# A change to a kernel

A Trainium2 kernel in raw Bass. Each change is traced through the code before it is run; then its result is given, and at the end why.

## The inputs

From the reference program:

~~~python
D_MODEL = 1024
BATCH = 1
SEQ = 256
DEPTH = 1
CHUNK = 64
N_ATTN_HEADS = 8
HEAD_DIM = 64
ATTN_WIDTH = N_ATTN_HEADS * HEAD_DIM
CONV_GROUPS = 8
CONV_WIDTH_CH = 512
CONV_K = 3
Q_BLOCK = 128
FFN_HIDDEN = int(math.ceil(8 * D_MODEL / 3 / 256) * 256)
RMS_EPS = 1e-6
_COLS = [ATTN_WIDTH, ATTN_WIDTH, ATTN_WIDTH, N_ATTN_HEADS,
         CONV_WIDTH_CH, CONV_WIDTH_CH, CONV_WIDTH_CH,
         D_MODEL, D_MODEL]
IN_COLS = sum(_COLS)
_SPLITS = list(np.cumsum(_COLS)[:-1])
MEM_LEN = 256
RET_HEADS = 4
RET_HEAD_DIM = 128
RET_WIDTH = RET_HEADS * RET_HEAD_DIM
DIFF_HEADS = 4
DIFF_HALF_DIM = 64
DIFF_V_DIM = 2 * DIFF_HALF_DIM
DIFF_WIDTH = DIFF_HEADS * DIFF_V_DIM
MIX_WIDTH = RET_WIDTH + DIFF_WIDTH
IN_COLS_2 = 4 * RET_WIDTH + 3 * DIFF_WIDTH
MEM_HEADS = 4
MEM_HEAD_DIM = D_MODEL // MEM_HEADS
D_FF = 2816
CHUNK_2 = 128
EPS = 1e-6
NEG_BIG = -1e30
_drawn_inputs = setup_inputs
def setup_inputs(seed=0):
    out = dict(first_inputs(seed))
    for name, value in second_inputs(seed + 1).items():
        if name != "x":
            out[name + "_2"] = value
    return out
def setup_inputs(seed=0):
    import zlib
    import numpy as np
    out = dict(_drawn_inputs(seed))
    spreads = {}
    factors = {'norm_ffn1_2': 8.0,
     'norm_mix_2': 4.164,
     'ret_norm_2': 8.0,
     'diff_q_norm_2': 8.0,
     'diff_k_norm_2': 8.0,
     'diff_norm_2': 64.0,
     'norm_mem_q_2': 8.0,
     'norm_mem_kv_2': 8.0,
     'mem_q_norm_2': 8.0,
     'mem_k_norm_2': 8.0,
     'norm_ffn2_2': 26.08,
     'norm_out_2': 8.384}
    for name, (base, spread) in spreads.items():
        noise = np.random.default_rng([zlib.crc32(name.encode()), seed]).standard_normal(out[name].shape)
        drawn = base * np.exp(spread * noise) if base else spread * noise
        out[name] = __import__('jax').numpy.asarray(drawn.astype(out[name].dtype))
    for name, factor in factors.items():
        out[name] = (out[name] * factor).astype(out[name].dtype)
    return out
~~~

## The kernel

This version passes the check below. Parts that the changes do not touch are left out, as marked.

~~~python
from contextlib import ExitStack
import concourse.bass as bass
from concourse import mybir
F32 = mybir.dt.float32
F32R = mybir.dt.float32r
ALU = mybir.AluOpType
ACT = mybir.ActivationFunctionType
AX = mybir.AxisListType.X
P = 128
T = 256
D = 1024
KD = D // P
HID = 2816
PAIRS = HID // (2 * P)
CH = 2048
RING = 3
EPS = 1e-6
LAM_INIT = 0.2
Q, K, V, GB, GC, HC, GATE_C, GATE_A = 0, 2, 4, 6, 8, 10, 12, 16
BR0, BR1, OUT1, MEMK = 20, 22, 24, 28
FFN = [32, 67, 128]
MEMV = [65, 100]
DQ, DK, DV, RQ, RK, RV, RG = 102, 104, 106, 108, 110, 112, 114
OUT2, MEMQ, OUTM = 116, 120, 124
CHUNKS = 161
FFN_CHUNKS = 3 * PAIRS
# ... lines 27 to 45 left out
S_FFN0, S_FFN1, S_MIX2, S_MEMQ, S_FFN2, S_OUT = range(6)
LAST = [OUT1 + 4, FFN[0] + FFN_CHUNKS, FFN[1] + FFN_CHUNKS, OUT2 + 4, OUTM + 4, FFN[2] + FFN_CHUNKS]
BY_TOKENS = [0, 2, 1, 3]
N_X0, N_MEM, N_POST0, N_FFN0, N_POST1, N_FFN1, N_MIX2, N_MEMQ, N_FFN2, N_OUT = range(10)
# ... lines 50 to 58 left out
def build(nc, a, out):
    with ExitStack() as ctx:
        def sb(name, shape, dt=F32):
            return ctx.enter_context(nc.sbuf_tensor(name, shape, dt))
        def sem(name):
            return ctx.enter_context(nc.semaphore(name))
# ... lines 65 to 67 left out
        x_n = sb("x_n", [P, 2, D])
# ... lines 69 to 80 left out
        norms = sb("norms", [P, 100])
# ... lines 82 to 104 left out
        gain_rows = k_T[:, :, :].rearrange("p a b -> p (a b)")
        m_n = gate[:, 8:16, :].rearrange("p a b -> p (a b)").rearrange("p (t d) -> p t d", t=2)
# ... lines 107 to 140 left out
        raw_q = gate[:, 8:16, :].rearrange("p a b -> p (a b)").rearrange("p (t n) -> p t n", t=2)
        p_memT = L0[:, :, :].rearrange("p a b -> p (a b)").rearrange("p (h k q) -> p h k q", h=2, k=2)
        ident = const[:, C_ID:C_ID + P]
        ones = const[:, C_ONE:C_ONE + P]
        halves = const[:, C_HALVES:C_HALVES + P]
        tri = const[:, C_TRI:C_TRI + T]
        causal = const[:, C_CAUSAL:C_CAUSAL + T]
# ... lines 148 to 153 stand in the diff
        diff_eps, diffk_eps = small[:, 80:82], small[:, 82:84]
        diff_f, diffk_f = small[:, 84:100], small[:, 100:116]
        do_f, do_eps = small[:, 116:124], small[:, 140:148]
        ro_mean, ro_f = small[:, 124:132], small[:, 132:140]
        q_sq = [h_sq, h_std]
        scratch = [sq_out[:, :], *(x[:, :, :].rearrange("p a b -> p (a b)") for x in (h_sq, h_std))]
        nmax, psum_, prec = small[:, 8:24], small[:, 24:40], small[:, 40:56]
        lam, lam_e, lam_p = small[:, 1:2], small[:, 2:4], small[:, 4:6]
        up_banks, gate_banks = (ctx.enter_context(nc.psum_tensor(n, [P, 2, 512], F32)) for n in ("up_banks", "gate_banks"))
        bank = [x[:, i, :] for x in (up_banks, gate_banks) for i in range(2)]
        bank += [ctx.enter_context(nc.psum_tensor(f"bank{i}", [P, 512], F32))[:, :] for i in range(4, 8)]
        pair = [b.rearrange("p (a t) -> p a t", a=2) for b in bank]
        quad = [b.rearrange("p (a t) -> p a t", a=4) for b in bank]
        UP, SUM, AUX, ACC = 0, 2, 3, 4
        gate_halves, up_halves = (x[:, :, :].rearrange("p m (s t) -> p m t s", s=2) for x in (gate_banks, up_banks))
        SCORES, TURN, VALUES = (ACC, ACC + 1, UP, UP + 1), (ACC + 2, SUM, SUM, UP), (ACC + 3, AUX, AUX, UP + 1)
# ... lines 170 to 176 stand in the diff
        gain_landed, gain_turned, gain_done = sem("gain_landed"), sem("gain_turned"), sem("gain_done")
        wf_landed, mem_landed, table_landed = sem("wf_landed"), sem("mem_landed"), sem("table_landed")
        landed = [sem(f"landed{i}") for i in range(RING)]
        half_landed, half_hi_done, half_lo_done = sem("half_landed"), sem("half_hi_done"), sem("half_lo_done")
        idle_ready = sem("idle_ready")
        hi_done, lo_done, used = sem("hi_done"), sem("lo_done"), sem("used")
        tokens_done, block_done = sem("tokens_done"), sem("block_done")
        up_free, up_free_act, scaled_done = sem("up_free"), sem("up_free_act"), sem("scaled_done")
        ssq_done, ms_done, std_done, r_done = sem("ssq_done"), sem("ms_done"), sem("std_done"), sem("r_done")
        diag_done, rows_done, rs_done = sem("diag_done"), sem("rows_done"), sem("rs_done")
        acc_done, acc_squared, m_gained = sem("acc_done"), sem("acc_squared"), sem("m_gained")
# ... lines 188 to 190 left out
        x_turned, x_done = sem("x_turned"), sem("x_done")
# ... lines 192 to 213 left out
        gate_read, gate_scaled, up_read, silu_scaled = sem("gate_read"), sem("gate_scaled"), sem("up_read"), sem("silu_scaled")
# ... lines 215 to 221 left out
        rows_landed, stored = sem("rows_landed"), sem("stored")
        nat_done = [sem(f"nat_done{i}") for i in range(2)]
        block = ctx.enter_context(nc.Block())
        w_in, w_in2 = a["w_in"][0], a["w_in_2"][0]
        def wait_read(engine, c):
            key = (c, 1) if c in BLOCKS else c
            engine.wait_ge(up_free_act if key in BY_ACT else up_free, FREED[key])
        def wait_scaled(engine, c):
            engine.wait_ge(scaled_done, BLOCKS.index(c) + 1)
        def token_result(engine, c, t):
            if t == 0:
                engine.wait_ge(tokens_done, TOKEN_PAIRS.index(c) + 1)
            else:
                engine.wait_ge(used, c + 2)
            return bank[UP + BANK[c + t]]
        def quarter(engine, n, q):
            if q < 3:
                engine.wait_ge(acc_done, 3 * n + q + 1)
            else:
                engine.wait_ge(used, LAST[n])
            return bank[ACC + q]
        def of_x(x, q):
            return x[:, q % 2, 512 * (q // 2):512 * (q // 2) + 512]
        def parameters(engine):
            engine.wait_ge(zeroed, 3)
            def rows(r, n, src, cols=P, at=0):
                engine.dma_start(par_rows[r:r + n, at:at + cols], src).then_inc(par_landed, 16)
# ... lines 249 to 257 left out
                rows(r, 1, a[name], 64, 0)
                rows(r, 1, a[name], 64, 64)
            for r, at, name in ((LAMQ, 0, "lambda_q1_2"), (LAMQ, 64, "lambda_q2_2"),
                                (LAMK, 0, "lambda_k1_2"), (LAMK, 64, "lambda_k2_2")):
                rows(r, 1, a[name], 64, at)
            for at in range(0, P, 32):
                rows(BF, 1, a["b_f"], 8, at)
# ... lines 265 to 270 stand in the diff
                return c % RING
            def free(c):
                if isinstance(c, int) and c < RING:
                    return
                sp.wait_ge(lo_done, c - RING + 1)
            def whole(c, w, col, place):
                free(c)
                sp.dma_start(stage[:, place, :].rearrange("p (k n) -> p k n", k=KD),
                             w.rearrange("(k p) n -> p k n", p=P)[:, :, bass.ds(col, 2 * P)]
                             ).then_inc(landed[place], 16)
            def rows(c, w, r, n, col, width, place):
                free(c)
                sp.dma_start(stage[:, place, :].rearrange("p (k n) -> p k n", k=n),
# ... lines 284 to 288 left out
            def norm_rows(name):
                sp.dma_start(gain_rows[:, :], a[name][0:1, :].to_broadcast([P, D])).then_inc(rows_landed, 16)
# ... lines 291 to 293 left out
            def feed_forward(base, w_g, g_col, w_u, u_col, w_d):
                whole(base, w_g, g_col, slot(base))
                whole(base + 1, w_u, u_col, slot(base + 1))
                with sp.Fori(0, PAIRS - 2) as t:
                    c = base + 2 + t * 3
                    whole(c, w_g, t * 256 + (g_col + 256), slot(base + 2))
                    rows(c + 1, w_d, t * 256, 2, 0, D, slot(base + 3))
# ... lines 301 to 306 left out
            for half in range(2):
                cols = slice(512 * half, 512 * half + 512)
                for t in range(2):
                    sp.dma_start(x_n[:, t, cols], a["x"][0, t * P:t * P + P, cols]).then_inc(x_landed[half], 16)
            wholes(Q + 1, w_in, 256, 1)
            sp.dma_start(const[:, P:C_END], a["consts"][:, P:C_END]).then_inc(const_landed, 16)
            wholes(K, w_in, 256 * 2, 1)
            sp.dma_start(wf[:, :, :], w_in.rearrange("(k p) n -> p k n", p=P)[:, :, 1536:1544]).then_inc(wf_landed, 16)
# ... lines 315 to 325 left out
            sp.wait_ge(pv_done, 4)
            norm_rows("norm_mix_post")
            for j in range(4):
                rows(OUT1 + j, a["w_out"][0], 256 * j, 2, 0, D, slot(OUT1 + j))
            token_pair(MEMK, a["mem_w_kv_2"][0], 0)
            token_pair(MEMK + 2, a["mem_w_kv_2"][0], 512)
            sp.wait_ge(m_gained, 4)
            norm_rows("norm_ffn_post")
            feed_forward(FFN[0], a["w_gate_up"][0], 0, a["w_gate_up"][0], HID, a["w_down"][0])
            token_pair(MEMV[0], a["mem_w_kv_2"][0], D)
            feed_forward(FFN[1], a["ffn1_w1_2"][0], 0, a["ffn1_w3_2"][0], 0, a["ffn1_w2_2"][0])
            token_pair(MEMV[1], a["mem_w_kv_2"][0], D + 512)
# ... lines 338 to 342 left out
            for j in range(4):
                rows(OUT2 + j, a["w_out_2"][0], (512 + 256 * j) % D, 2, 0, D, slot(OUT2 + j))
            for p in range(2):
                token_pair(MEMQ + 2 * p, a["mem_w_q_2"][0], 512 * p)
            for j in range(4):
                rows(OUTM + j, a["mem_w_o_2"][0], 256 * j, 2, 0, D, slot(OUTM + j))
            sp.wait_ge(m_gained, 8)
            sp.wait_ge(pv_done, 6)
            norm_rows("norm_out_2")
            feed_forward(FFN[2], a["ffn2_w1_2"][0], 0, a["ffn2_w3_2"][0], 0, a["ffn2_w2_2"][0])
            for j in range(2):
# ... lines 354 to 361 stand in the diff
                pe.matmul(dst, w, x, start=first, stop=False, skip_group_check=not group)
                pe.matmul(dst, w, lo_x, start=False, stop=False, skip_group_check=not group)
                return pe.matmul(dst, lo_w, x, start=False, stop=last, skip_group_check=not group)
            def up_bank(c):
                pe.wait_ge(lo_done, c + 1)
                up_bank_free(c)
            def up_bank_free(c):
                if c in AFTER_FFN:
                    pe.wait_ge(up_read, PAIRS * AFTER_FFN[c] + PAIRS)
                elif isinstance(BEFORE[c], tuple):
                    pe.wait_ge(up_free, FREED[BEFORE[c]])
                elif BEFORE[c] is not None:
                    wait_read(pe, BEFORE[c])
            def first_product():
                wh, wl = (w[:, 0, :].rearrange("p (k n) -> p k n", k=KD) for w in (w_hi, w_lo))
                dst = pair[UP + BANK[Q]]
                for half, (high_ready, low_ready) in enumerate(((half_hi_done, half_lo_done), (hi_done, lo_done))):
                    pe.wait_ge(high_ready, 1)
                    for k in range(4 * half, 4 * half + 4):
# ... lines 381 to 383 left out
                        for m in range(2):
                            w = wh[:, k, m * P:m * P + P]
# ... lines 386 to 388 left out
                    for k in range(4 * half, 4 * half + 4):
                        for m in range(2):
                            mm = pe.matmul(dst[:, m, :], wl[:, k, m * P:m * P + P], act_hi[:, k, :], start=False, stop=k == KD - 1,
                                           skip_group_check=True)
                mm.then_inc(used, 1)
            def up_high_first(c, between=None):
                wh, wl = (w[:, c % RING, :].rearrange("p (k n) -> p k n", k=KD) for w in (w_hi, w_lo))
# ... lines 396 to 410 left out
                mm.then_inc(used, 1)
            def up_product(dst, place, hi, lo, ready=None, base=0):
                wh = w_hi[:, place, :].rearrange("p (k n) -> p k n", k=KD)
                wl = w_lo[:, place, :].rearrange("p (k n) -> p k n", k=KD)
# ... lines 415 to 425 left out
                mm.then_inc(used, 1)
            def up_blocks(c):
                pe.wait_ge(lo_done, c + 1)
                wh = w_hi[:, c % RING, :].rearrange("p (k n) -> p k n", k=KD)
                wl = w_lo[:, c % RING, :].rearrange("p (k n) -> p k n", k=KD)
# ... lines 431 to 445 left out
                mm.then_inc(used, 1)
# ... lines 447 to 452 left out
            def up_tok(c, hi, lo, half, ready=None, base=0, after_group=None):
                cc = c + half
                pe.wait_ge(lo_done, cc + 1)
                wh = w_hi[:, cc % RING, :].rearrange("p (k n) -> p k n", k=4)
                wl = w_lo[:, cc % RING, :].rearrange("p (k n) -> p k n", k=4)
# ... lines 458 to 471 left out
                mm.then_inc(used, 1)
# ... lines 473 to 480 left out
            def turn_x(n, h):
                for p in (2 * h, 2 * h + 1):
                    for t in range(2):
                        pe.wait_ge(x_done, 4 * n + 2 * h + max(t, p % 2) + 1)
                        for m in range(2):
                            d0 = (2 * p + m) * P
                            mm = pe.transpose(pair[ACC + p][:, m, t * P:t * P + P], x_n[:, t, d0:d0 + P], ident)
# ... lines 488 to 491 left out
            def logits(g, first, bias):
# ... lines 493 to 496 left out
                for j in (b, b + 1):
                    for i in range(2):
                        own = slice(64 * i, 64 * i + 64)
                        mm = pe.matmul(pair[ACC + b + i][:, j - b, 0:nk], q_T[own, j, qt * P:qt * P + P],
                                       k_T[own, j, 0:nk], start=True, stop=not bias)
                    if bias:
                        for i in range(2):
                            own = slice(64 * i, 64 * i + 64)
                            mm = pe.matmul(pair[ACC + b + i][:, j - b, 0:nk], sel_r[own, 2 * j + i, :],
                                           negc[own, 0:nk], start=False, stop=True)
                mm.then_inc(lg_done, 2)
            def down(c, hid_hi, hid_lo, first, done=None, cleared=None, cleared_before=0, between=None):
                pe.wait_ge(lo_done, c + 1)
                wh = w_hi[:, c % RING, :].rearrange("p (k n) -> p k n", k=2)
                wl = w_lo[:, c % RING, :].rearrange("p (k n) -> p k n", k=2)
                down_product(wh, wl, hid_hi, hid_lo, first, done, cleared, cleared_before, between)
            def down_product(wh, wl, hid_hi, hid_lo, first, done=None, cleared=None, cleared_before=0, between=None, order=range(4)):
                for q in order:
                    if cleared is not None:
                        pe.wait_ge(cleared, cleared_before + q + 1)
# ... lines 517 to 522 stand in the diff
                    if done is not None and q < 3:
                        mm.then_inc(done, 1)
                mm.then_inc(used, 1)
            def ffn_chunk(c, f, i, first, place):
                pe.wait_ge(ffn_lo_done, i + (f * PAIRS + 1))
                pe.wait_ge(lo_done, c + 1)
                hid_hi, hid_lo = (last_hi, last_lo) if first == "last" else (ffn_hi, ffn_lo)
                wh = w_hi[:, place, :].rearrange("p (k n) -> p k n", k=2)
                wl = w_lo[:, place, :].rearrange("p (k n) -> p k n", k=2)
                down_product(wh, wl, hid_hi, hid_lo, first == "first", acc_done if first == "last" else None,
                             k_done if f == 0 and first == "first" else None,
                             order=BY_TOKENS if f == 2 and first == "last" else range(4))
            def halves_product(banks, place, ready=None, base=0, between=None):
                wh = w_hi[:, place, :].rearrange("p (k n) -> p k n", k=KD)
                wl = w_lo[:, place, :].rearrange("p (k n) -> p k n", k=KD)
                def high(m, k):
                    return pe.matmul(banks[:, m, :], wh[:, k, m * P:m * P + P],
                                     act_both[:, k, :, :].rearrange("p s t -> p (s t)"),
                                     start=k == 0, stop=False, skip_group_check=True)
                def low(m, k):
                    return pe.matmul(banks[:, m, T:2 * T], wl[:, k, m * P:m * P + P], act_both[:, k, 0, :],
                                     start=False, stop=k == KD - 1, skip_group_check=True)
                if ready is None:
# ... lines 546 to 559 left out
                mm.then_inc(used, 1)
            def feed_forward(f, prep, norm, banks_before, extra=None, between=None):
# ... lines 562 to 571 left out
                def body(t, first):
                    c = base + 2 + t * 3
                    pe.wait_ge(lo_done, c + 1)
                    pe.wait_ge(gate_read, t + (n + 1))
# ... lines 576 to 589 left out
                pe.wait_ge(gate_read, n + PAIRS - 1)
                halves_product(gate_banks, (last - 3) % RING)
                pe.wait_ge(lo_done, last - 1)
                pe.wait_ge(up_read, n + PAIRS - 1)
# ... lines 594 to 596 left out
                pe.wait_ge(gate_read, n + PAIRS)
# ... lines 598 to 602 left out
            pe.transpose(bank[SUM][:, 0:KD], first_rows[:, :], ident[0:KD, 0:KD]).then_inc(gain_turned, 1)
# ... lines 604 to 624 left out
            pe.transpose(bank[SUM][:, 0:P], par_rows[:, :], ident).then_inc(par_turned, 1)
# ... lines 626 to 633 left out
            pe.matmul(bank[SUM][:, 0:2], ones, lam_p, start=True, stop=True).then_inc(lam_done, 1)
# ... lines 635 to 689 left out
            def branch(j):
# ... lines 691 to 693 left out
                wh = w_hi[:, c % RING, :].rearrange("p (k n) -> p k n", k=4)
                wl = w_lo[:, c % RING, :].rearrange("p (k n) -> p k n", k=4)
                for t in range(2):
                    if j >= 2:
                        pe.wait_ge(br_free, 2 * (j - 2) + t + 1)
                    ts = slice(t * P, t * P + P)
# ... lines 700 to 705 left out
                mm.then_inc(used, 1)
# ... lines 707 to 924 left out
        def _(act):
            copy, table_exp = ACT.Copy, ACT.Exp
            def hi(c):
                place = c % RING
                act.wait_ge(landed[place], 16 * (c // RING + 1))
                if c >= RING:
                    act.wait_ge(used, c - RING + 1)
                act.activation(w_hi[:, place, :], stage[:, place, :], copy).then_inc(hi_done, 1)
            def hi_in_loop(t, first):
                place = first % RING
                act.wait_ge(landed[place], t * 16 + 16 * (first // RING + 1))
                act.wait_ge(used, t * 3 + (first - RING + 1))
                act.activation(w_hi[:, place, :], stage[:, place, :], copy).then_inc(hi_done, 1)
            def gained(gains, col, turned, after, blocks=range(KD)):
                for b in blocks:
                    act.wait_ge(x_turned, 4 * turned + b // 2 + 1)
                    if b == 0 and after:
                        act.wait_ge(used, after)
                    act.activation(act_hi[:, b, :], pair[ACC + b // 2][:, b % 2, :], copy,
                                   scale=gains[:, col + b:col + b + 1]).then_inc(act_hi_done, 1)
            def warm(function):
                act.activation(small[:, 6:7], eps, function)
            def square(n, q, src):
                if 4 * n + q >= 3:
                    act.wait_ge(ssq_done, 4 * n + q - 2)
                act.activation(scratch[(4 * n + q) % 3], src, ACT.Square, accum_out=square_sums[n][:, q:q + 1]
                               ).then_inc(ssq_done, 1)
            def squares(n, s, quarters=range(4)):
                for q in quarters:
                    act.wait_ge(x_done, 4 * s + q + 1)
# ... lines 955 to 958 left out
            def deviation(n):
                act.wait_ge(ms_done, n + 1)
                act.activation(deviations[n], mean_sq[n], ACT.Sqrt, bias=eps, scale=1.0 / D).then_inc(std_done, 1)
            def rows_out(n, of):
                act.wait_ge(rows_done, ROWS.index(n) + 1)
                act.activation(rs[:, :], bank[of][:, 0:T], copy).then_inc(rs_done, 1)
            def result(c):
                act.wait_ge(used, c + 1)
                return pair[UP + BANK[c]]
            def scaled_tok(c, t, to, r):
                act.activation(to, token_result(act, c, t), copy, scale=r[:, t:t + 1]).then_inc(up_free_act, 1)
            def exps(tile, L, nk, halves=False):
                act.wait_ge(*((max_half, 1) if halves else (max_done, tile + 1)))
                o = 8 * (tile % 2)
                for m in range(8):
                    if halves and m == 4:
                        act.wait_ge(max_done, tile + 1)
                    e = act.activation(L[:, m, 0:nk], L[:, m, 0:nk], table_exp, bias=nmax[:, o + m:o + m + 1],
                                       accum_out=psum_[:, o + m:o + m + 1])
                e.then_inc(exp_done, 1)
            def feed_forward(f):
                base = FFN[f]
                def hidden(t, i):
                    act.wait_ge(gate_scaled, t + (f * PAIRS + i + 1))
                    act.activation(silu, g_s, ACT.Silu).then_inc(silu_done, 1)
                def hidden_hi(t, i, after, to):
                    act.wait_ge(h_done, t + (f * PAIRS + i + 1))
                    if after is not None:
                        act.wait_ge(used, after)
                    act.activation(to, h_T, copy).then_inc(ffn_hi_done, 1)
                hidden(0, 0)
                hidden_hi(0, 0, None if f == 0 else FFN[f - 1] + FFN_CHUNKS, ffn_hi[:, :, :])
                with act.Fori(0, PAIRS - 2) as t:
# ... lines 992 to 999 left out
                hidden(PAIRS - 2, 1)
                hidden_hi(PAIRS - 2, 1, None, last_hi[:, :, :])
# ... lines 1002 to 1006 left out
            for half, done in enumerate((half_landed, landed[0])):
                act.dma_start(stage[:, 0, half * CH // 2:(half + 1) * CH // 2].rearrange("p (k n) -> p k n", k=KD // 2),
                              w_in.rearrange("(k p) n -> p k n", p=P)[:, half * KD // 2:(half + 1) * KD // 2, 0:2 * P]
                              ).then_inc(done, 16)
            act.wait_ge(idle_ready, 1)
            act.wait_ge(zeroed, 2)
            warm(ACT.Sqrt)
            second = slice(CH // 2, CH)
            act.wait_ge(gain_done, 1)
            gained(first_gain, 0, 0, 0, range(0, 4))
            act.wait_ge(landed[0], 16)
            act.activation(w_hi[:, 0, second], stage[:, 0, second], copy).then_inc(hi_done, 1)
            gained(first_gain, 0, 0, 0, range(4, KD))
# ... lines 1020 to 1027 stand in the diff
            act.wait_ge(zeroed, 6)
            act.activation(wf_hi4, wf4, copy).then_inc(wf_hi_done, 1)
            hi(4)
            hi(5)
            hi(6)
            hi(7)
            act.wait_ge(r_done, N_X0 + 1)
            scaled_tok(V, 0, v_tok[:, 0, :], factors[N_X0])
            act.wait_ge(fz_done, 1)
            act.activation(fe, fe, table_exp).then_inc(fexp_done, 1)
            scaled_tok(V, 1, v_tok[:, 1, :], factors[N_X0])
            act.wait_ge(fexp_done, 1)
            act.activation(fe, fe, ACT.Ln, bias=1.0).then_inc(fln_done, 1)
            hi(8)
            act.wait_ge(lam_done, 1)
            act.activation(lam_e, bank[SUM][:, 0:2], table_exp).then_inc(lamx_done, 1)
            act.wait_ge(table_landed, 64)
            act.activation(sel_r, sel, copy)
# ... lines 1046 to 1049 left out
            act.activation(negc, bank[AUX][:, T:2 * T], copy, scale=-1.0).then_inc(negc_done, 1)
# ... lines 1051 to 1060 left out
            def conv_hi(b):
# ... lines 1062 to 1064 left out
                act.activation(mix_hi[:, b, :], y_T[:, b % 2, :], copy).then_inc(mixhi_done, 1)
            def keep_probs(e, to):
                act.wait_ge(tp_done, e + 1)
                act.activation(to, quad[ACC + (e if e < 6 else e - 6) % 4], copy).then_inc(tp_free, 1)
# ... lines 1069 to 1092 left out
            for b in range(4):
                act.wait_ge(pv_done, b + 1)
                act.activation(mix_hi[:, 4 + b, :], pair[ACC + b][:, 0, :], copy).then_inc(mixhi_done, 1)
# ... lines 1096 to 1110 left out
            def merged_hi(b):
                act.wait_ge(merged_turned, b // 2 + 1)
                act.activation(act_hi[:, b, :], pair[UP + b // 2 % 2][:, b % 2, :], copy).then_inc(act_hi_done, 1)
# ... lines 1114 to 1117 left out
            act.wait_ge(used, GATE_A + 4)
# ... lines 1119 to 1122 left out
            def key_read(p, t):
                src = token_result(act, MEMK + 2 * p, t)
                if p:
                    wait_read(act, MEMK + t)
                for i in range(2):
                    h = 2 * p + i
                    act.activation(forget[:, 2 * t + i, :], src[:, 256 * i:256 * i + 256], ACT.Square,
                                   accum_out=k_f[:, 2 * h + t:2 * h + t + 1])
                act.activation(raw_k[:, t, 512 * p:512 * p + 512], src, copy).then_inc(up_free_act, 1)
            for b in range(KD):
# ... lines 1133 to 1136 left out
                if b == 0:
                    act.wait_ge(used, BR1 + 2)
                act.activation(mix_hi[:, b, :], pair[MEM_TURN[b // 2]][:, b % 2, :], copy,
                               scale=par[:, G_MEMKV + b:G_MEMKV + b + 1]).then_inc(mem_hi_done, 1)
# ... lines 1141 to 1193 left out
            def diff_query_in(t):
                src = token_result(act, DQ, t)
                act.activation(q_sq[t][:, :, :].rearrange("p a b -> p (a b)"), src, ACT.Square).then_inc(dqsq_done, 1)
                act.activation(raw_dq[t], src, copy).then_inc(up_free_act, 1)
            def diff_queries(t):
                act.wait_ge(aux_done, A_DQ[t] + 1)
                act.activation(q_T[:, :, t * P:t * P + P], quad[AUX], copy, scale=par[:, DQN:DQN + 1]).then_inc(aux_free, 1)
            def diff_key_in(t):
                src = token_result(act, DK, t)
                act.activation(k_sq[t], src, ACT.Square).then_inc(ksq_done, 1)
                act.activation(k_n[t], src, copy).then_inc(up_free_act, 1)
            def diff_key_deviation(t):
# ... lines 1206 to 1208 left out
                act.activation(s, s, ACT.Sqrt, bias=diffk_eps[:, t:t + 1], scale=1.0 / 64).then_inc(kd_done, 1)
            def diff_keys(t):
                act.wait_ge(aux_done, A_DK[t] + 1)
                act.activation(k_T[:, :, t * P:t * P + P], quad[AUX], copy, scale=par[:, DKN:DKN + 1]).then_inc(aux_free, 1)
# ... lines 1213 to 1245 left out
            def head_sums(bank_, t, to, place, done, function, shift=None):
                for h in range(4):
                    i = slice(4 * t + h, 4 * t + h + 1)
                    bias = 0.0 if shift is None else shift[:, i]
                    e = act.activation(place[:, h, :], quad[bank_][:, h, :], function, bias=bias, accum_out=to[:, i])
                e.then_inc(done, 1)
            def head_deviations(t, to, summed, done):
                act.wait_ge(summed, t + 1)
                s = to[:, 4 * t:4 * t + 4]
                act.activation(s, s, ACT.Sqrt, bias=eps, scale=1.0 / P).then_inc(done, 1)
# ... lines 1256 to 1259 left out
            for t in range(2):
                act.wait_ge(dmean_done, t + 1)
                s = do_f[:, 4 * t:4 * t + 4]
                act.activation(s, s, ACT.Sqrt).then_inc(dd_done, 1)
            hi(114)
            def diff_hi(t):
                act.wait_ge(dt_done, t + 1)
                if t == 0:
                    act.wait_ge(used, MEMV[1] + 2)
                act.activation(mix_hi[:, 4:8, t * P:t * P + P], quad[AUX], copy, scale=par[:, DIFN:DIFN + 1]).then_inc(dhi_done, 1)
# ... lines 1270 to 1276 left out
            def silu_gate(t):
                act.activation(rg_s[t], token_result(act, RG, t), ACT.Silu, scale=factors[N_MIX2][:, t:t + 1]).then_inc(up_free_act, 1)
# ... lines 1279 to 1292 left out
            for t in range(2):
                act.wait_ge(rt_done, t + 1)
                act.activation(mix_hi[:, 0:4, t * P:t * P + P], quad[UP + t], copy, scale=par[:, RETN:RETN + 1]).then_inc(rhi_done, 1)
# ... lines 1296 to 1302 left out
            def query_in(p, t):
                src = token_result(act, MEMQ + 2 * p, t)
                if p:
                    wait_read(act, MEMQ + t)
                for i in range(2):
                    h = 2 * p + i
                    act.activation(forget[:, 2 * t + i, :], src[:, 256 * i:256 * i + 256], ACT.Square,
                                   accum_out=q_f[:, 2 * h + t:2 * h + t + 1])
                act.activation(raw_q[:, t, 512 * p:512 * p + 512], src, copy).then_inc(up_free_act, 1)
# ... lines 1312 to 1318 left out
            def mem_exps(h):
                act.wait_ge(max_done, 4 + h + 1)
                for t in range(2):
                    i = 2 * h + t
                    e = act.activation(p_mem[:, i, :], pair[SCORES[h]][:, t, :], table_exp, bias=nmax[:, i:i + 1],
                                       scale=q_f[:, i:i + 1], accum_out=psum_[:, i:i + 1])
                e.then_inc(exp_done, 1)
            def mem_out(h):
                act.wait_ge(tp_done, 9 + h + 1)
                act.activation(p_memT[:, h % 2, :, :], pair[TURN[h]], copy).then_inc(tp_free, 1)
            def mem_hi(h):
                act.wait_ge(pv_done, 6 + h + 1)
                if h == 0:
                    act.wait_ge(used, OUT2 + 4)
                act.activation(mix_hi[:, 2 * h:2 * h + 2, :], pair[VALUES[h]], copy).then_inc(mixhi_done, 2)
# ... lines 1334 to 1351 left out
            warm(ACT.Sqrt)
# ... lines 1353 to 1367 left out
            rows_out(N_FFN2, ACC)
            hi(131)
            feed_forward(2)
            warm(ACT.Sqrt)
            def last_square(i):
                act.wait_ge(x_done, 4 * S_OUT + i + 1)
                square(N_OUT, i, of_x(x_n, BY_TOKENS[i]))
            def last_deviation(t):
                act.wait_ge(ms_done, N_OUT + t + 1)
                act.activation(deviations[N_OUT][:, t:t + 1], mean_sq[N_OUT][:, t:t + 1], ACT.Sqrt, bias=eps, scale=1.0 / D
                               ).then_inc(std_done, 1)
# ... lines 1379 to 1392 stand in the diff
            def then(ins):
                steps[0] += 1
                ins.then_inc(dve_step, 1)
                dve.wait_ge(dve_step, steps[0])
            def over(r, n=2, p=slice(0, P)):
                return r[p, None, :].to_broadcast([p.stop - p.start, n, T])
            def lo(c):
                place = c % RING
                dve.wait_ge(hi_done, c + 1)
                dve.tensor_tensor(w_lo[:, place, :], stage[:, place, :], w_hi[:, place, :].bitcast(F32),
                                  ALU.subtract).then_inc(lo_done, 1)
# ... lines 1404 to 1408 left out
            def gained(gains, col, prep, blocks=range(KD)):
                for b in blocks:
                    dve.wait_ge(act_hi_done, 8 * prep + b // 2 * 2 + 2)
                    dve.scalar_tensor_tensor(act_lo[:, b, :], pair[ACC + b // 2][:, b % 2, :], gains[:, col + b:col + b + 1],
                                             act_hi[:, b, :].bitcast(F32), ALU.mult, ALU.subtract
                                             ).then_inc(act_lo_done, 1)
            def mean_square(n):
                dve.wait_ge(ssq_done, 4 * n + 4)
                dve.tensor_tensor(mean_sq[n], square_sums[n][:, 0:2], square_sums[n][:, 2:4], ALU.add).then_inc(ms_done, 1)
            def inverse(n):
                dve.wait_ge(std_done, n + 1)
                dve.reciprocal(factors[n], deviations[n]).then_inc(r_done, 1)
# ... lines 1421 to 1428 left out
            def residual(s, q, scale=None):
                src, x = quarter(dve, s, q), of_x(x_n, q)
                if scale is None:
                    dve.tensor_tensor(x, src, x, ALU.add).then_inc(x_done, 1)
                else:
                    dve.scalar_tensor_tensor(x, src, scale, x, ALU.mult, ALU.add).then_inc(x_done, 1)
            def after_norm(n, s, rows):
                dve.wait_ge(rows_landed, 16 * rows)
                for q in range(4):
                    dve.wait_ge(ssq_done, 4 * n + q + 1)
                    gains = gain_rows[:, 512 * (q // 2):512 * (q // 2) + 512]
                    dve.tensor_tensor(of_x(m_n, q), quarter(dve, s, q), gains, ALU.mult).then_inc(m_gained, 1)
# ... lines 1441 to 1443 left out
                for q in range(4):
                    x, t = of_x(x_n, q), q % 2
                    dve.scalar_tensor_tensor(x, of_x(m_n, q), factors[n][:, t:t + 1], x, ALU.mult, ALU.add).then_inc(x_done, 1)
            def result(c):
                dve.wait_ge(used, c + 1)
                return pair[UP + BANK[c]]
            def scaled(c, to, r, then_low=None):
                if c not in BLOCKS:
                    dve.tensor_tensor(to, result(c), over(r), ALU.mult).then_inc(up_free, 1)
                    return
                for m in range(2):
                    if m == 0:
                        dve.wait_ge(block_done, BLOCKS.index(c) + 1)
                    else:
                        lo(then_low)
                        dve.wait_ge(used, c + 1)
# ... lines 1460 to 1462 left out
                dve.tensor_tensor(to, to, over(r), ALU.mult).then_inc(scaled_done, 1)
# ... lines 1464 to 1472 left out
            def read_scores(g, first):
# ... lines 1474 to 1477 left out
                for i in range(2):
                    m = 2 * b + i
                    src = pair[ACC + b - b % 2 + i][:, b % 2, 0:nk]
                    if first == 0:
                        ins = dve.scalar_tensor_tensor(L[:, m, :], src, c_tok[:, qt, m:m + 1],
                                                       causal[:, T - nk:T], ALU.add, ALU.add)
                    else:
                        ins = dve.scalar_tensor_tensor(L[:, m, :], src, diff_f[:, 8 * qt + m:8 * qt + m + 1],
# ... lines 1486 to 1488 left out
            def gate_sum(done):
                dve.wait_ge(used, done)
                dve.tensor_reduce(g_s, gate_halves, AX, ALU.add).then_inc(gate_read, 1)
            def feed_forward(f, extra=None):
                base = FFN[f]
                def gate_part(t, i):
# ... lines 1495 to 1499 left out
                    dve.wait_ge(gate_read, t + n)
                    dve.tensor_tensor(g_s, g_s, over(rs), ALU.mult).then_inc(gate_scaled, 1)
                def silu_part(t, i):
                    dve.wait_ge(silu_done, t + (f * PAIRS + i + 1))
                    dve.tensor_tensor(silu, silu, over(rs), ALU.mult).then_inc(silu_scaled, 1)
                def up_part(t, i, chunk, to=ffn_lo[:, :, :], of=ffn_hi[:, :, :]):
                    n = f * PAIRS + i + 1
                    dve.wait_ge(used, t * 3 + (chunk + 1))
                    dve.tensor_reduce(u_s, up_halves, AX, ALU.add).then_inc(up_read, 1)
# ... lines 1509 to 1512 left out
                    dve.tensor_tensor(to, h_T, of.bitcast(F32), ALU.subtract).then_inc(ffn_lo_done, 1)
# ... lines 1514 to 1527 left out
                gate_part(PAIRS - 2, 1)
                lo(last)
                silu_part(PAIRS - 2, 1)
                up_part(PAIRS - 2, 1, base + 3, last_lo[:, :, :], last_hi[:, :, :])
# ... lines 1532 to 1536 left out
            dve.tensor_copy(first_gain[:, :], bank[SUM][:, 0:KD]).then_inc(gain_done, 1)
            def half_lo(half, ready, done):
                dve.wait_ge(ready, 1)
                dve.tensor_tensor(w_lo[:, 0, half], stage[:, 0, half], w_hi[:, 0, half].bitcast(F32), ALU.subtract
                                  ).then_inc(done, 1)
            dve.wait_ge(half_landed, 16)
            dve.tensor_copy(w_hi[:, 0, 0:CH // 2], stage[:, 0, 0:CH // 2]).then_inc(half_hi_done, 1)
            gained(first_gain, 0, 0, range(0, 4))
            half_lo(slice(0, CH // 2), half_hi_done, half_lo_done)
            gained(first_gain, 0, 0, range(4, KD))
            half_lo(slice(CH // 2, CH), hi_done, lo_done)
            lo(1)
            mean_square(N_X0)
# ... lines 1550 to 1564 stand in the diff
            scaled(K, k_T[:, 0:2, :], rs)
            lo(5)
            scaled(K + 1, k_T[:, 2:4, :], rs)
            dve.wait_ge(par_turned, 1)
            dve.tensor_copy(par[:, :], bank[SUM][:, 0:P]).then_inc(par_ready, 1)
            dve.wait_ge(par_ready, 1)
            dve.tensor_tensor(lam_p[0:64, 0:1], par[0:64, LAMQ:LAMQ + 1], par[0:64, LAMK:LAMK + 1], ALU.mult)
# ... lines 1572 to 1575 left out
            dve.tensor_tensor(fz, bank[AUX][:, 0:T], rs[:, :], ALU.mult).then_inc(aux_free, 1)
            dve.wait_ge(aux_free, A_F + 1)
            then(dve.tensor_scalar(fz, fz, par[:, BF:BF + 1], None, ALU.add))
# ... lines 1579 to 1585 left out
            then(dve.tensor_tensor(lam, lam_e[:, 1:2], lam_e[:, 0:1], ALU.subtract))
            then(dve.tensor_scalar(lam, lam, -LAM_INIT, None, ALU.add))
            then(dve.tensor_scalar(par[:, DIFN:DIFN + 1], par[:, DIFN:DIFN + 1], 1.0 - LAM_INIT, None, ALU.mult))
            dve.wait_ge(aux_done, A_LOGF + 1)
            dve.tensor_copy(logf_tok[:, :, :].rearrange("p t q -> p (t q)"), bank[AUX][:, 0:2 * P]).then_inc(aux_free, 1)
# ... lines 1591 to 1594 left out
            for r in (slice(32, 64), slice(96, P)):
                ins = dve.scalar_tensor_tensor(negc[r], bank[AUX][r, T:2 * T], -1.0, negc[r].bitcast(F32),
# ... lines 1597 to 1651 left out
            def merge(j):
                cols = slice(512 * (j // 2), 512 * (j // 2) + 512)
                dve.wait_ge(gates_done, 2 * j + 2)
                for t in range(2):
                    if t == 0:
                        dve.wait_ge(br_half, j + 1)
                    else:
                        dve.wait_ge(used, BR0 + j + 1)
                    c, y = gate_c[:, t, cols], (gate_c, gate_a)[j % 2][:, t, cols]
                    dve.tensor_tensor(y, bank[ACC + 2 * (j % 2) + t], y, ALU.mult).then_inc(br_free, 1)
                    if j % 2:
                        dve.wait_ge(br_free, 2 * j + t + 1)
                        dve.tensor_tensor(c, c, y, ALU.add).then_inc(merged, 1)
# ... lines 1665 to 1688 left out
            dve.scalar_tensor_tensor(k_eps, deviations[N_MEM], EPS, deviations[N_MEM], ALU.mult, ALU.mult).then_inc(keps_done, 1)
# ... lines 1690 to 1734 left out
            dve.scalar_tensor_tensor(diff_eps, std, 64 * EPS, std, ALU.mult, ALU.mult).then_inc(teps_done, 1)
# ... lines 1736 to 1739 left out
            def diff_key_sums(t):
                dve.wait_ge(ksq_done, t + 1)
                dve.tensor_reduce(diffk_f[:, 8 * t:8 * t + 8], groups(k_sq[t]), AX, ALU.add).then_inc(ksum_done, 1)
# ... lines 1743 to 1776 left out
            def difference(tile, L, nk):
# ... lines 1778 to 1782 left out
                for h in range(4):
                    ins = dve.scalar_tensor_tensor(L[:, 2 * h, 0:nk], L[:, 2 * h + 1, 0:nk], prec[:, o + 2 * h + 1:o + 2 * h + 2],
# ... lines 1785 to 1797 left out
            for t in range(2):
                dve.wait_ge(dsum_done, t + 1)
                s = slice(4 * t, 4 * t + 4)
                dve.scalar_tensor_tensor(do_f[:, s], do_f[:, s], 1.0 / P, do_eps[:, s], ALU.mult, ALU.add).then_inc(dmean_done, 1)
# ... lines 1802 to 1817 left out
            dve.tensor_tensor(a_T1, quad[ACC + 2], decay[:, :, 0:P], ALU.mult).then_inc(at_done, 1)
# ... lines 1819 to 1915 left out
            part = slice(0, CH // 2)
            dve.tensor_tensor(w_lo[:, 129 % RING, part], stage[:, 129 % RING, part], w_hi[:, 129 % RING, part].bitcast(F32), ALU.subtract)
            gained(par, G_FFN2, 6, range(4, KD))
            mean_square(N_FFN2)
            part = slice(CH // 2, CH)
            dve.tensor_tensor(w_lo[:, 129 % RING, part], stage[:, 129 % RING, part], w_hi[:, 129 % RING, part].bitcast(F32), ALU.subtract
                              ).then_inc(lo_done, 1)
            inverse(N_FFN2)
            spread(N_FFN2)
            lo(130)
            gate_sum(FFN[2] + 1)
            lo(131)
            feed_forward(2)
# ... lines 1929 to 1949 stand in the diff
                dve.wait_ge(r_done, N_OUT + t + 1)
            def last_scale(j):
                y = m_n[:, 0, 512 * j:512 * j + 512]
                dve.wait_ge(m_gained, 8 + j + 1)
                dve.tensor_scalar(y, y, factors[N_OUT][:, 0:1], None, ALU.mult).then_inc(nat_done[0], 1)
            last_residual(0)
            last_gains(0)
# ... lines 1957 to 1972 stand in the diff
            def then(ins):
                steps[0] += 1
                ins.then_inc(pool_step, 1)
                pool.wait_ge(pool_step, steps[0])
            pool.memset(small[:, :], 0.0).then_inc(zeroed, 1)
            pool.memset(eps_t[:, :], EPS).then_inc(zeroed, 1)
            pool.memset(par_rows[:, :], 0.0).then_inc(zeroed, 1)
# ... lines 1980 to 2022 left out
~~~

## The check

Each version is built for the chip and then run in the instruction-level simulator with its race detector on. The run must end, and the outputs must be finite and agree with the reference within bounds. A version can fail by a data race, a semaphore race, a deadlock, NaN or inf, wrong values, a read of memory that it has not written, or a refusal by the build. The simulator fills memory that was never written with NaN and refuses most reads of bytes that still belong to an earlier tile.

## Change 1, to the kernel above

~~~diff
--- before.py
+++ after.py
@@ -148,6 +148,7 @@
         eps = eps_t[:, :]
         raw_k = L1[:, :, :].rearrange("p a b -> p (a b)").rearrange("p (t n) -> p t n", t=2)
         square_sums = [norms[:, 4 * n:4 * n + 4] for n in range(10)]
+        last_sums = norms[:, 0:3]
         mean_sq, deviations, factors = ([norms[:, at + 2 * n:at + 2 * n + 2] for n in range(10)] for at in (40, 60, 80))
         q_eps, q_f = small[:, 58:60], small[:, 60:68]
         k_eps, k_f = small[:, 68:70], small[:, 72:80]
@@ -170,7 +171,7 @@
         TURN_Q = (SUM, AUX, ACC, ACC + 1)
         MEM_TURN = (SUM, AUX, UP, UP + 1)
         DIFF_OUT, RET_OUT = (ACC + 3, SUM), (SUM, AUX)
-        last_done = sem("last_done")
+        last_done, last_bias_done = sem("last_done"), sem("last_bias_done")
         x_landed = [sem(f"x_landed{i}") for i in range(2)]
         const_landed, par_landed = sem("const_landed"), sem("par_landed")
         ident_landed = sem("ident_landed")
@@ -265,6 +266,9 @@
         def store(engine, t, j):
             cols = slice(512 * j, 512 * j + 512)
             engine.dma_start(out[0, P * t:P * t + P, cols], m_n[:, t, cols]).then_inc(stored, 16)
+        def store_part(engine, part):
+            cols = slice(256 * part, 256 * part + 256)
+            engine.dma_start(out[0, P:2 * P, cols], m_n[:, 1, cols]).then_inc(stored, 16)
         @block.sync
         def _(sp):
             def slot(c):
@@ -354,8 +358,12 @@
                 sp.wait_ge(nat_done[0], j + 1)
                 store(sp, 0, j)
             sp.wait_ge(last_done, 1)
-            store(sp, 1, 1)
-            sp.wait_ge(stored, 64)
+            store_part(sp, 2)
+            sp.wait_ge(nat_done[1], 1)
+            store_part(sp, 0)
+            sp.wait_ge(last_done, 2)
+            store_part(sp, 3)
+            sp.wait_ge(stored, 96)
         @block.tensor
         def _(pe):
             def three(dst, w, lo_w, x, lo_x, first, last, group=True):
@@ -517,6 +525,15 @@
                     if between is not None and q == 3:
                         between()
                     ts, ns = slice(q % 2 * P, q % 2 * P + P), slice(512 * (q // 2), 512 * (q // 2) + 512)
+                    if order is BY_TOKENS and q == 3:
+                        for at in (0, 256):
+                            for k in range(2):
+                                cols = slice(512 + at, 512 + at + 256)
+                                mm = three(bank[ACC + q][:, at:at + 256], hid_hi[:, k, ts], hid_lo[:, k, ts], wh[:, k, cols],
+                                           wl[:, k, cols], False, k == 1, group=False)
+                            if at == 0:
+                                mm.then_inc(done, 1)
+                        continue
                     for k in range(2):
                         mm = three(bank[ACC + q], hid_hi[:, k, ts], hid_lo[:, k, ts], wh[:, k, ns], wl[:, k, ns],
                                    first and k == 0, done is not None and k == 1, group=False)
@@ -1020,8 +1037,8 @@
             hi(1)
             for q in range(4):
                 square(N_X0, q, of_x(x_n, q))
+            hi(2)
             deviation(N_X0)
-            hi(2)
             rows_out(N_X0, SUM)
             hi(3)
             act.wait_ge(wf_landed, 16)
@@ -1379,14 +1396,22 @@
             for i in range(3):
                 last_square(i)
             last_deviation(0)
-            last_square(3)
-            last_deviation(1)
+            for part in range(2):
+                act.wait_ge(x_done, 4 * S_OUT + 4 + part)
+                act.wait_ge(ssq_done, 4 * N_OUT + 1 + part)
+                act.activation(scratch[(4 * N_OUT + 3 + part) % 3][:, 0:256], x_n[:, 1, 512 + 256 * part:768 + 256 * part], ACT.Square,
+                               accum_out=last_sums[:, part:part + 1]).then_inc(ssq_done, 1)
+            act.wait_ge(last_bias_done, 1)
+            act.wait_ge(ssq_done, 4 * N_OUT + 5)
+            act.activation(deviations[N_OUT][:, 1:2], last_sums[:, 1:2], ACT.Sqrt, bias=last_sums[:, 2:3], scale=1.0 / D
+                           ).then_inc(std_done, 1)
             act.wait_ge(r_done, N_OUT + 2)
             act.wait_ge(m_gained, 11)
-            y = m_n[:, 1, 0:512]
-            act.activation(y, y, copy, scale=factors[N_OUT][:, 1:2]).then_inc(nat_done[1], 1)
-            act.wait_ge(nat_done[1], 1)
-            store(act, 1, 0)
+            for part in range(2):
+                y = m_n[:, 1, 256 * part:256 * part + 256]
+                act.activation(y, y, copy, scale=factors[N_OUT][:, 1:2]).then_inc(nat_done[1], 1)
+            act.wait_ge(nat_done[1], 2)
+            store_part(act, 1)
         @block.vector
         def _(dve):
             steps = [0]
@@ -1550,15 +1575,15 @@
             inverse(N_X0)
             dve.wait_ge(ident_landed, 16)
             spread(N_X0)
-            lo(2)
             dve.wait_ge(rs_done, 1)
             def query(c):
                 src, b = result(c), 2 * (c - Q)
                 dve.scalar_tensor_tensor(q_T[:, b:b + 2, :], src, 0.125, over(rs), ALU.mult, ALU.mult).then_inc(up_free, 1)
             query(Q)
             dve.wait_ge(zeroed, 6)
+            lo(2)
+            query(Q + 1)
             lo(3)
-            query(Q + 1)
             dve.wait_ge(wf_hi_done, 1)
             dve.tensor_tensor(wf_lo4, wf4, wf_hi4.bitcast(F32), ALU.subtract).then_inc(wf_lo_done, 1)
             lo(4)
@@ -1929,21 +1954,29 @@
             dve.wait_ge(rows_landed, 48)
             def last_residual(i):
                 q = BY_TOKENS[i]
-                if i < 3:
-                    dve.wait_ge(acc_done, 3 * S_OUT + i + 1)
-                else:
-                    dve.wait_ge(used, LAST[S_OUT])
+                dve.wait_ge(acc_done, 3 * S_OUT + i + 1)
                 x = of_x(x_n, q)
                 dve.scalar_tensor_tensor(x, bank[ACC + q], 0.5, x, ALU.mult, ALU.add).then_inc(x_done, 1)
+            def last_part(part):
+                if part:
+                    dve.wait_ge(used, LAST[S_OUT])
+                else:
+                    dve.wait_ge(acc_done, 3 * S_OUT + 4)
+                x = x_n[:, 1, 512 + 256 * part:768 + 256 * part]
+                dve.scalar_tensor_tensor(x, bank[ACC + 3][:, 256 * part:256 * part + 256], 0.5, x, ALU.mult, ALU.add).then_inc(x_done, 1)
             def last_gains(i):
                 q = BY_TOKENS[i]
                 dve.wait_ge(x_done, 4 * S_OUT + i + 1)
                 gains = gain_rows[:, 512 * (q // 2):512 * (q // 2) + 512]
                 dve.tensor_tensor(of_x(m_n, q), of_x(x_n, q), gains, ALU.mult).then_inc(m_gained, 1)
-            def last_mean(t):
-                dve.wait_ge(ssq_done, 4 * N_OUT + 2 * t + 2)
-                dve.tensor_tensor(mean_sq[N_OUT][:, t:t + 1], square_sums[N_OUT][:, 2 * t:2 * t + 1],
-                                  square_sums[N_OUT][:, 2 * t + 1:2 * t + 2], ALU.add).then_inc(ms_done, 1)
+            def last_mean():
+                dve.wait_ge(ssq_done, 4 * N_OUT + 2)
+                dve.tensor_tensor(mean_sq[N_OUT][:, 0:1], square_sums[N_OUT][:, 0:1], square_sums[N_OUT][:, 1:2], ALU.add
+                                  ).then_inc(ms_done, 1)
+            def last_bias():
+                dve.wait_ge(ssq_done, 4 * N_OUT + 4)
+                then(dve.tensor_tensor(last_sums[:, 2:3], square_sums[N_OUT][:, 2:3], last_sums[:, 0:1], ALU.add))
+                dve.tensor_scalar(last_sums[:, 2:3], last_sums[:, 2:3], 1.0 / D, EPS, ALU.mult, ALU.add).then_inc(last_bias_done, 1)
             def last_inverse(t):
                 dve.wait_ge(std_done, N_OUT + t + 1)
                 dve.reciprocal(factors[N_OUT][:, t:t + 1], deviations[N_OUT][:, t:t + 1]).then_inc(r_done, 1)
@@ -1957,16 +1990,19 @@
             last_residual(1)
             last_gains(1)
             last_residual(2)
-            last_mean(0)
+            last_mean()
             last_gains(2)
-            last_residual(3)
+            last_part(0)
             last_inverse(0)
+            last_part(1)
             last_scale(0)
-            last_mean(1)
+            last_bias()
             last_scale(1)
             last_inverse(1)
-            dve.scalar_tensor_tensor(m_n[:, 1, 512:D], x_n[:, 1, 512:D], factors[N_OUT][:, 1:2], gain_rows[:, 512:D],
-                                     ALU.mult, ALU.mult).then_inc(last_done, 1)
+            for part in range(2):
+                cols = slice(512 + 256 * part, 768 + 256 * part)
+                dve.scalar_tensor_tensor(m_n[:, 1, cols], x_n[:, 1, cols], factors[N_OUT][:, 1:2], gain_rows[:, cols],
+                                         ALU.mult, ALU.mult).then_inc(last_done, 1)
         @block.gpsimd
         def _(pool):
             steps = [0]
~~~

### Trace

1. Hunks in order.
   - `last_sums = norms[:, 0:3]`: a new alias on columns 0 to 2.
   - New semaphore `last_bias_done`.
   - `store_part`: 256-column stores of token tile 1.
   - SP tail: waits on `last_done` 1, `nat_done[1]` 1, `last_done` 2, `stored` 96.
   - PE `down_product`: for `order is BY_TOKENS and q == 3`, bank ACC+3 is computed as two 256-column halves, with an extra `acc_done` increment after the first.
   - ACT start: `hi(2)` goes before `deviation(N_X0)`.
   - ACT tail: two half squares, a Sqrt with a pointer bias, two half scales.
   - DVE start: `lo(2)` goes after `query(Q)`, and `query(Q + 1)` before `lo(3)`.
   - DVE tail: `last_part`, `last_mean`, `last_bias`, two final half products.

2. Does `last_sums` clobber live data? `square_sums[0]` is columns 0:4 and belongs to N_X0. Its printed reader is `mean_square(N_X0)`, whose `ms_done` leads `deviation(N_X0)` on ACT, far before the tail. `square_sums[9]` is 36:40, and the other groups start at 40, 60 and 80. The old columns are dead and no live group shares them.

3. Does `accum_out` add to the stale value in columns 0 and 1? `exps` reuses `psum_[:, o + m]` with `o = 8 * (tile % 2)` through the same argument, and no printed line clears it between tiles. The accumulator therefore delivers that instruction's sum. Column 2 is written by DVE before its first new read.

4. SP tail count. The stores are (0,0), (0,1), part 2, part 0, part 3 on SP, and part 1 on ACT: six times 16 is 96, which equals the wait. Part 2 covers columns 512:768, written by the first final product (`last_done` 1); part 3 follows `last_done` 2. Part 0 follows `nat_done[1]` 1, and ACT waits for 2 before part 1. All four quarters of tile 1 are stored once, each after its producer.

5. PE counts. `BY_TOKENS` is [0, 2, 1, 3] and S_OUT is 5, so `acc_done` stands at 15 before this chunk. Quarters 0, 2 and 1 bring 16, 17 and 18. The first half of quarter 3 brings 19. After the second half, `mm` is a different matmul, and it carries `used`. `order` is this list only for f == 2 and "last", where `done` is `acc_done`. `last_part(0)` waits for 15 + 4 = 19; `last_part(1)` waits for `used`. The arithmetic agrees, and `start` stays False, so partial sums in the other half survive.

6. What may PE and DVE do at once in that bank? After the increment at `at == 0`, PE goes straight on with six matmuls into `bank[ACC + 3][:, 256:512]`, with no wait. DVE on `acc_done` 19 executes `dve.scalar_tensor_tensor(x, bank[ACC + 3][:, 0:256], 0.5, ...)`. The bytes are disjoint: 0 to 1023 against 1024 to 2047 of the partition.

   Both ranges, however, are one 2 KiB bank, as `bank{i}` is `[P, 512]` F32, and both accesses span all 128 partitions. The Trainium skill's PSUM page says that a TensorE write and a VectorE read in the same bank and quadrant at once collide even at disjoint columns, raising an error and returning wrong data; guarding must be by bank and quadrant.

7. Does another wait order the read after the second half? Before `last_part(0)` DVE runs `last_residual(2)` (`acc_done` 18), `last_mean()` (`ssq_done` 38) and `last_gains(2)` (`x_done` 23). None depends on the second half's matmuls. The only signal for them is `used` at `LAST[S_OUT]`, waited on in `last_part(1)`, afterwards. The removed code read this bank after `used` alone, so the change removes that protection for the first half. DVE's earlier work may delay the read past PE's end on some timings, but delay is not an order. The finding stands: an unordered access pair in one bank.

8. Do older lines split a bank likewise? `gained` on DVE waits for `act_hi_done, 8 * prep + b // 2 * 2 + 2`, which holds it until ACT has read both halves of that bank. `token_result` uses `BANK[c + t]`, a bank per token tile. These respect whole banks. The inside of `up_blocks` is left out, so it gives no evidence.

9. ACT tail values. Three `last_square` calls bring `ssq_done` to 39. Part 0 waits for `x_done` 24 and `ssq_done` 37, then makes 40; part 1 waits for 25 and 38, then makes 41. Scratch indices are 39 % 3 = 0 and 40 % 3 = 1, last used by squares 36 and 37, whose completions are 37 and 38. Each reuse is covered by its wait.

10. `last_bias` waits for `ssq_done` 40, which covers quarter 1 of x and half 0. Its first step goes through `then`, so the second reads finished data. ACT waits for `last_bias_done` and for 41, then forms sqrt(s1/D + (s2 + s0)/D + EPS), the same quantity as before. `std_done` reaches 11 = N_OUT + 2 and `r_done` 11. `m_gained` 11 precedes the half scales. A per-partition bias pointer is legal on ACT.

11. Early reorder. `lo_done` still rises in order 1, 2, 3, 4. `query(Q)` needs `used` 1, which needs chunk 0; `query(Q + 1)` needs chunk 1, whose `lo(1)` precedes. `hi(2)` needs only `landed[2]`. One question is whether PE demands `lo_done` 3 before the row products that lead to `rs_done`, since `lo(2)` now follows that wait; PE lines 604 to 624 are left out, so no deadlock can be claimed.

12. Weighing. Counts, sums and stores hold. The printed fault is bank ACC+3: PE writes its right half while DVE may read its left half, ordered by nothing. No earlier failure is shown. The forecast is a data race in the form of a PSUM bank conflict, with some doubt over whether the check judges by bank or by bytes.

Verdict before the run: it fails with a data race (chance of passing: 24 in 100).

### Result

The version failed with a data race.

~~~text
PsumBankConflict: PSUM bank conflict (core 0): DVE READ(bank7) and the earlier PE WRITE(bank7) both use PSUM bank 7, partitions 0-31, and nothing orders them: the earlier instruction is PE instruction #5066 and engine DVE is only synchronized with PE instructions through #5060.
Prior Instruction I-4036 :  PE Matmult out=[dt.float32@bank7_set+256:[[512, 128], [1, 256]]] in=[dt.float32r@w_hi_set+3840:[[6144, 128], [1, 256]], dt.float32r@last_lo_set+384:[[512, 128], [1, 128]]] start_tensor_calc=False stop_tensor_calc=True tile_size=(128, 128) tile_position=(0, 0)  update:S[used]++1
Current Instruction I-6057 : DVE TensorScalarPtr wait:S[acc_done]>=19 out=[dt.float32@x_n_set+1536:[[2048, 128], [1, 256]]] in=[dt.float32@bank7_set:[[512, 128], [1, 256]], 0.5, dt.float32@x_n_set+1536:[[2048, 128], [1, 256]]] op0=AluOpType.mult reverse0=False op1=AluOpType.add reverse1=False apply_transpose=False is_tensor_scalar_addr=False is_scalar_tensor_tensor=True is_tensor_tensor_scan=False negate_second_output=False  update:S[x_done]++1
~~~

## Trying a fix

Steps 6 and 7 found it: on `acc_done` 19, I-6057 reads columns 0:256 of `bank7`, ordered only through PE #5060, while #5066 (I-4036, carrying `used`) writes at +256. PE must wait for that read; moving DVE's wait to `used` would undo the early read.

~~~diff
--- before.py
+++ after.py
@@ -534,4 +534,5 @@
                             if at == 0:
                                 mm.then_inc(done, 1)
+                                pe.wait_ge(x_done, 4 * S_OUT + 4)
                         continue
                     for k in range(2):
~~~

`last_part(0)` brings `x_done` to 24 after reading the left half, so the six right-half matmuls follow that read, and `last_part(1)` still waits for `used`. No cycle appears: everything DVE runs before `last_part(0)` needs at most `acc_done` 19, `ssq_done` 38 and `x_done` 23, none of which needs the right half. A fault later in the tail may have been hidden, but steps 9 and 10 hold. Chance of passing: 90 in 100.

The patched version passed the check.

The pass confirms that waiting for `x_done` 24 orders the pair without a deadlock; the patched version was not run on a chip. It cures the fault: the early read, the split and the separate stores stay. Given up is the overlap of the six right-half matmuls with DVE's left-half read and with the DVE work before it. Waiting for `used` in `last_part(0)` would also mend it, at the price of the early read.

## Why change 1 failed

The rule comes from the message and from the Trainium skill's PSUM page: TensorE's writes and VectorE's reads must be ordered wherever they share a bank and a group of 32 partitions, whichever columns they touch. Before the change, `last_residual(3)` waited for `used` at `LAST[S_OUT]`, which the last matmul into this bank carries, so the read followed every write.

A run on a chip would go wrong if the two overlapped in time: that page measured such a pair giving an error and wrong data. Not run here.

The trace in hindsight. The forecast was right. Step 6 decided it and step 7 closed it; both hold.

Step 8 rests on left-out lines for `token_result`, since `BANK` is not printed. Step 11 leaves its question open for the same reason. Step 3 infers accumulator behaviour from `exps`.

The result settles the doubt in step 12: the check judges by bank, as the disjoint columns did not help. The patched version's pass settles the deadlock doubt of step 11 for the simulator, and agrees with the counts of steps 4, 5, 9 and 10, though it tested no hunk alone.

To carry over. When a producer signals after part of a PSUM bank and keeps writing the rest, check that the reader waits for the last matmul into that bank and those partitions, or that the producer waits for the read before it writes on; disjoint columns do not separate TensorE and VectorE.
